# A change to a kernel

A Trainium2 kernel in Tile for eight cores. Each change is traced through the code before it is run; then its result is given, and at the end why.

## The inputs

From the reference program:

~~~python
D_MODEL = 1024
BATCH = 1
SEQ = 256
DEPTH = 1
MEM_LEN = 256
MEM_HEADS = 4
MEM_HEAD_DIM = D_MODEL // MEM_HEADS
A_HEADS = 8
A_HEAD_DIM = 64
A_WIDTH = A_HEADS * A_HEAD_DIM
MOBA_BLOCK = 256
MOBA_TOPK = 3
B_HEADS = 4
B_QK_DIM = 64
B_V_DIM = 2 * B_QK_DIM
B_QK_WIDTH = B_HEADS * 2 * B_QK_DIM
B_WIDTH = B_HEADS * B_V_DIM
MIX_WIDTH = A_WIDTH + B_WIDTH
IN_WIDTH = 3 * A_WIDTH + 2 * B_QK_WIDTH + B_WIDTH
IN_SPLITS = [A_WIDTH, 2 * A_WIDTH, 3 * A_WIDTH, 3 * A_WIDTH + B_QK_WIDTH, 3 * A_WIDTH + 2 * B_QK_WIDTH]
N_ATT_HEADS = A_HEADS + B_HEADS
REL_BUCKETS = 32
REL_MAX_DIST = 128
D_FF = -(-8 * D_MODEL // (3 * 256)) * 256
Q_BLOCK = 128
EPS = 1e-6
NEG_INF = -1e30
kernel_name = "hybrid_moba_diffattn_parallel_heads"
_drawn_inputs = setup_float32
def setup_float32(seed: int = 0) -> dict:
    key = jax.random.key(0)
    ks = jax.random.split(key, 24)
    f32 = jnp.float32
    def w(k, shape, fan_in):
        return jax.random.normal(k, shape, f32) * (fan_in ** -0.5)
    def gain(k, shape):
        return 1.0 + 0.02 * jax.random.normal(k, shape, f32)
    return {
        "x": jax.random.normal(ks[0], (BATCH, SEQ, D_MODEL), f32),
        "mem": jax.random.normal(ks[1], (BATCH, MEM_LEN, D_MODEL), f32),
        "mix_norm_g": gain(ks[2], (DEPTH, D_MODEL)),
        "w_in": w(ks[3], (DEPTH, D_MODEL, IN_WIDTH), D_MODEL),
        "moba_out_g": gain(ks[4], (DEPTH, A_WIDTH)),
        "diff_lambda": 0.1 * jax.random.normal(ks[5], (DEPTH, 4, B_QK_DIM), f32),
        "diff_subln_g": gain(ks[6], (DEPTH, B_V_DIM)),
        "w_out": w(ks[7], (DEPTH, MIX_WIDTH, D_MODEL), MIX_WIDTH),
        "rel_bias_table": 0.5 * jax.random.normal(ks[8], (REL_BUCKETS, N_ATT_HEADS), f32),
        "cross_norm_g": gain(ks[9], (DEPTH, D_MODEL)),
        "mem_norm_g": gain(ks[10], (DEPTH, D_MODEL)),
        "w_cq": w(ks[11], (DEPTH, D_MODEL, MEM_HEADS * MEM_HEAD_DIM), D_MODEL),
        "w_ck": w(ks[12], (DEPTH, D_MODEL, MEM_HEADS * MEM_HEAD_DIM), D_MODEL),
        "w_cv": w(ks[13], (DEPTH, D_MODEL, MEM_HEADS * MEM_HEAD_DIM), D_MODEL),
        "w_co": w(ks[14], (DEPTH, MEM_HEADS * MEM_HEAD_DIM, D_MODEL), MEM_HEADS * MEM_HEAD_DIM),
        "ffn_norm_g": gain(ks[15], (DEPTH, D_MODEL)),
        "w_gate": w(ks[16], (DEPTH, D_MODEL, D_FF), D_MODEL),
        "w_up": w(ks[17], (DEPTH, D_MODEL, D_FF), D_MODEL),
        "w_down": w(ks[18], (DEPTH, D_FF, D_MODEL), D_FF),
        "final_norm_g": gain(ks[19], (D_MODEL,)),
    }
def setup_float32(seed=0):
    import zlib
    import numpy as np
    out = dict(_drawn_inputs(seed))
    spreads = {}
    factors = {'moba_out_g': 5.146,
     'diff_subln_g': 5.799,
     'cross_norm_g': 8.0,
     'mem_norm_g': 8.0,
     'ffn_norm_g': 4.955,
     'final_norm_g': 2.853}
    for name, (base, spread) in spreads.items():
        noise = np.random.default_rng([zlib.crc32(name.encode()), seed]).standard_normal(out[name].shape)
        drawn = base * np.exp(spread * noise) if base else spread * noise
        out[name] = __import__('jax').numpy.asarray(drawn.astype(out[name].dtype))
    for name, factor in factors.items():
        out[name] = (out[name] * factor).astype(out[name].dtype)
    return out
def setup_inputs():
    return {k: jnp.asarray(v).astype(jnp.bfloat16) for k, v in setup_float32(0).items()}
~~~

## The kernel

This version passes the check below.

~~~python
import math
import ml_dtypes
import numpy as np
import concourse.bass as bass
from concourse import mybir
BF = mybir.dt.bfloat16
HF = mybir.dt.float16
F32 = mybir.dt.float32
Alu = mybir.AluOpType
Act = mybir.ActivationFunctionType
AX = mybir.AxisListType
ENG = mybir.EngineType
GROUPS = [list(range(8))]
ALL = ("core_a", "core_b", "hbm")
EPS = 1e-6
NEG = -1e30
LAMBDA_INIT = 0.8 - 0.6 * math.exp(0.0)
BUCKET_STARTS = list(range(17)) + [19, 21, 24, 27, 31, 35, 40, 46, 52, 59, 67, 77, 87, 99, 113]
FF = [(0, 128), (128, 128), (256, 96)]
def input_shard_spec():
    return {
        "w_in": (None, None, "hbm"),
        "moba_out_g": (None, ("core_a", "core_b")),
        "w_out": (None, None, ALL),
        "w_cq": (None, None, ("core_a", "core_b")),
        "w_ck": (None, None, ("core_a", "core_b")),
        "w_cv": (None, None, ("core_a", "core_b")),
        "w_co": (None, None, ALL),
        "cross_norm_g": (None, ALL),
        "ffn_norm_g": (None, ALL),
        "w_gate": (None, None, ALL),
        "w_up": (None, None, ALL),
        "w_down": (None, ALL, None),
    }
def _bucket_onehot():
    oh = np.zeros((33, 512), np.float32)
    for j in range(512):
        d = 255 - j
        if d < 0:
            oh[32, j] = 1.0
        else:
            oh[max(b for b, s in enumerate(BUCKET_STARTS) if d >= s), j] = 1.0
    return oh.astype(ml_dtypes.bfloat16)
def _identities():
    eye = np.eye(128, dtype=np.float32)
    return np.concatenate([eye, eye[::-1]], axis=1).astype(ml_dtypes.bfloat16)
def _row_group_ones():
    key = np.arange(128) // 8
    return (key[:, None] == key[None, :]).astype(np.float32)
def kernel(tc, ins, outs):
    nc = tc.nc
    c_ident = nc.inline_tensor(_identities(), name="c_ident")
    c_onehot = nc.inline_tensor(_bucket_onehot(), name="c_onehot")
    c_rows = nc.inline_tensor(_row_group_ones(), name="c_rows")
    w_in = ins["w_in"][0].rearrange("(k p) n -> p k n", p=128)
    def kpn(name):
        return ins[name][0].rearrange("(k p) n -> p k n", p=128)
    with (
        tc.sbuf_pool(name="sb", bufs=1) as sb,
        tc.psum_pool(name="ps", bufs=1) as ps,
    ):
        def tl(shape, dt, name):
            return sb.tile(shape, dt, name=name)
        def psf(name):
            return ps.tile([128, 512], F32, name=name, tag="mm", bufs=5)
        def psm(name, dt=HF):
            return ps.tile([128, 1024], dt, name=name, tag="mm", bufs=5)
        def psr(name):
            return ps.tile([128, 512], F32, name=name, tag="tr", bufs=2)
        def psb(name, dt=HF):
            return ps.tile([128, 1024], dt, name=name, tag="tr", bufs=2)
        all1 = [tl([128, 8, 128], HF, f"all1{t}") for t in range(2)]
        sa1 = tl([128, 8, 2], F32, "sa1")
        all2 = tl([128, 8, 128], HF, "all2")
        sa2 = tl([128, 8, 2], F32, "sa2")
        all3 = [tl([128, 8, 128], HF, f"all3{j}") for j in range(2)]
        all4 = [tl([128, 8, 128], HF, f"all4{t}") for t in range(2)]
        sa4 = tl([128, 8, 2], F32, "sa4")
        red = [[tl([128, 8, 64], BF, f"red{t}{n}") for n in range(2)] for t in range(2)]
        fin = [tl([128, 1024], BF, "fin0")] + [tl([64, 1024], BF, f"fin1{h}") for h in range(2)]
        shared = [*all1, sa1, all2, sa2, *all3, *all4, sa4, *red[0], *red[1], *fin]
        with (
            tc.collective(replica_groups=GROUPS, sems=17, shared_outs=[a[:] for a in shared]) as cc,
            tc.manual_schedule(engines={ENG.PE, ENG.DVE, ENG.Activation, ENG.SP, ENG.Pool}),
            nc.allow_low_precision("row statistics travel as fp16 shares"),
        ):
            body(tc, nc, cc, sb, ps, tl, psf, psb, psm, psr, ins, outs, c_ident, c_onehot, c_rows, w_in, kpn,
                 all1, sa1, all2, sa2, all3, all4, sa4, red, fin)
def body(tc, nc, cc, sb, ps, tl, psf, psb, psm, psr, ins, outs, c_ident, c_onehot, c_rows, w_in, kpn,
         all1, sa1, all2, sa2, all3, all4, sa4, red, fin):
    sem_no = iter(range(17))
    def gather(dst, src, rearrange=None, sizes=None, repeat="R p f -> S p R f"):
        sem = cc.sems[next(sem_no)]
        if rearrange is None:
            inc = cc.remote_dma_broadcast_einops(dst, src, remote_sem=sem, repeat=repeat, **({"sizes": sizes} if sizes else {}))
        else:
            inc = cc.remote_dma_broadcast_einops(dst, src, remote_sem=sem, rearrange=rearrange, **({"sizes": sizes} if sizes else {}))
        cc.wait_inc(sem, inc, acquire=[dst])
    def after(inst, *others):
        for o in others:
            tc.add_manual_dep(inst.ins, o.ins.name,
                              mybir.DependencyInfo(mybir.DependencyClass.Sync, mybir.DependencyReason.DATA),
                              reason="keep this load behind the exchange")
    warm = tl([128, 512], BF, "warm")
    nc.vector.memset(warm[:], 0.0)
    tabt = tl([33, 12], BF, "tabt")
    nc.vector.memset(tabt[32:33, :], NEG)
    mh = tl([128, 2], F32, "mh")
    nc.vector.memset(mh[:], -0.5)
    epst = tl([128, 1], F32, "epst")
    nc.vector.memset(epst[:], EPS)
    scr = tl([128, 4], F32, "scr")
    def preload(func, i):
        nc.scalar.activation(scr[:, i:i + 1], epst[:], func)
    def spare(name):
        return ps.tile([128, 512], F32, name=name, tag="wup", bufs=1)
    wup = [spare("wup")]
    def warmup(n, cols=512):
        for i in range(n):
            nc.tensor.matmul(wup[0][:, 0:cols], warm[:, 0:128], warm[:, 0:cols], start=True, stop=True)
    xt = [tl([128, 1024], BF, f"xt{t}") for t in range(2)]
    idj = tl([128, 256], BF, "idj")
    ident, flip = idj[:, 0:128], idj[:, 128:256]
    onehot = tl([33, 512], BF, "onehot")
    grA = tl([8, 128], BF, "grA")
    nc.sync.dma_start(out=xt[0][:], in_=ins["x"][0, 0:128, :])
    nc.scalar.dma_start(out=idj[:], in_=c_ident[:, :])
    nc.sync.dma_start(out=xt[1][:], in_=ins["x"][0, 128:256, :])
    nc.scalar.preload_act_table_set("natural_log_exp_and_others")
    nc.scalar.dma_start(out=tabt[0:32, :], in_=ins["rel_bias_table"][:, :])
    nc.scalar.dma_start(out=onehot[:], in_=c_onehot[:, :])
    nc.gpsimd.dma_start(out=grA[:], in_=ins["mix_norm_g"][0].rearrange("(k p) -> k p", p=128))
    grB = tl([12, 128], BF, "grB")
    lamb = tl([128, 256], BF, "lamb")
    nc.gpsimd.dma_start(out=grB[4:12, :], in_=ins["mem_norm_g"][0].rearrange("(k p) -> k p", p=128))
    nc.gpsimd.dma_start(out=grB[0:1, :], in_=ins["cross_norm_g"][:, :])
    nc.gpsimd.dma_start(out=grB[1:2, :], in_=ins["moba_out_g"][:, :])
    nc.gpsimd.dma_start(out=grB[2:3, :], in_=ins["diff_subln_g"][:, :])
    nc.gpsimd.dma_start(out=grB[3:4, :], in_=ins["ffn_norm_g"][:, :])
    nc.gpsimd.dma_start(out=lamb[:], in_=ins["diff_lambda"].rearrange("o a b -> o (a b)").broadcast_to([128, 256]))
    pid_s = nc.sync.partition_id()
    pair_s = pid_s // 2
    wq, wk, wv = (tl([128, 8, 128], BF, n) for n in ("wq", "wk", "wv"))
    nc.sync.dma_start(out=wq[:], in_=w_in[:, :, bass.ds(pair_s * 128, 128)])
    nc.sync.dma_start(out=wk[:], in_=w_in[:, :, bass.ds(pair_s * 128 + 512, 128)])
    pid_v = nc.vector.partition_id()
    half_v = pid_v % 2
    pid_p = nc.tensor.partition_id()
    ones_h = tl([128, 128], HF, "ones_h")
    nc.vector.memset(ones_h[:], 1.0)
    zer = tl([128, 8], F32, "zer")
    nc.vector.memset(zer[:], 0.0)
    ones_f = tl([128, 1], F32, "ones_f")
    nc.vector.memset(ones_f[:], 1.0)
    pay4 = [tl([128, 128], HF, f"pay4{t}") for t in range(2)]
    pay1 = [tl([128, 128], HF, f"pay1{t}") for t in range(2)]
    kinds = tl([128, 2], F32, "kinds")
    nc.vector.memset(kinds[:, 0:1], 0.0)
    nc.vector.memset(kinds[:, 1:2], 1.0)
    kind = tl([128, 1], F32, "kind")
    nc.vector.tensor_copy(kind[:], kinds[:, bass.ds(half_v, 1)])
    mhk = tl([128, 1], F32, "mhk")
    nc.vector.tensor_scalar(mhk[:], kind[:], -0.5, None, op0=Alu.mult)
    nkind = tl([128, 1], F32, "nkind")
    nc.vector.tensor_scalar(nkind[:], kind[:], -1.0, 1.0, op0=Alu.mult, op1=Alu.add)
    def power(dst, src, exponent, scale=1.0, bias=None):
        lg = tl([128, src.shape[1]], F32, "lg_" + dst.tensor.name)
        nc.scalar.activation(lg[:], src, Act.Ln, scale=scale, bias=0.0 if bias is None else bias)
        nc.scalar.activation(dst, lg[:], Act.Exp, scale=exponent)
    def mean_of_shares(out, sa, name, eps=EPS):
        n = sa.shape[1]
        j8 = tl([128, n], F32, name)
        nc.vector.scalar_tensor_tensor(j8[:], sa, eps / n, zer[:, 0:n], op0=Alu.add, op1=Alu.add, accum_out=out)
    warmup(3)
    junk = tl([128, 1024], BF, "junk")
    junkv = tl([128, 512], F32, "junkv")
    ss1 = tl([128, 2], F32, "ss1")
    r1 = tl([128, 2], F32, "r1")
    nc.scalar.activation(junk[:], xt[0][:], Act.Square, scale=1.0 / 32, accum_out=ss1[:, 0:1])
    nc.scalar.activation(junk[:], xt[1][:], Act.Square, scale=1.0 / 32, accum_out=ss1[:, 1:2])
    tabx = tl([33, 2, 4, 2], BF, "tabx")
    nc.vector.tensor_copy(tabx[:, :, :, 0], tabt[:, 0:8].rearrange("b (p m) -> b m p", m=2))
    nc.vector.tensor_copy(tabx[:, :, :, 1], tabt[:, 8:12].unsqueeze(1).broadcast_to([33, 2, 4]))
    tabs = tl([33, 2], BF, "tabs")
    nc.vector.tensor_copy(tabs[:].unsqueeze(2), tabx[:].rearrange("b m p k -> b m (p k)")[:, :, bass.ds(pid_v, 1)])
    def raw_transposes(src, tps, t, ks=range(8)):
        for k in ks:
            nc.tensor.transpose(tps[k // 4][:, (k % 4) * 256 + t * 128:(k % 4) * 256 + (t + 1) * 128],
                                src[t][:, k * 128:(k + 1) * 128], ident)
    def evac_scaled(dst, tps, g, parts):
        for eng, kk, a, b in parts:
            v_ = tps[kk][:, a * 256:b * 256].rearrange("p (k q) -> p k q", q=256)
            if eng == "v":
                nc.vector.tensor_tensor(dst[:, kk * 4 + a:kk * 4 + b, :], v_,
                                        g[:, kk * 4 + a:kk * 4 + b].unsqueeze(2).broadcast_to([128, b - a, 256]), op=Alu.mult)
            else:
                for k in range(a, b):
                    nc.scalar.activation(dst[:, kk * 4 + k, :], tps[kk][:, k * 256:(k + 1) * 256], Act.Copy,
                                         scale=g[:, kk * 4 + k:kk * 4 + k + 1])
    xT = tl([128, 8, 256], HF, "xT")
    tps = [psb(f"xtp{kk}", BF) for kk in range(2)]
    raw_transposes(xt, tps, 0)
    warmup(1)
    bps = [psf(f"bps{i}") for i in range(2)]
    for i in range(2):
        nc.tensor.matmul(bps[i][0:2, 0:256], tabs[:], onehot[:, i * 256:(i + 1) * 256], start=True, stop=True)
    gpa = psf("gpa")
    nc.tensor.matmul(gpa[:, 0:8], grA[:], ident[0:8, 0:8], start=True, stop=True)
    raw_transposes(xt, tps, 1)
    brow = tl([2, 512], BF, "brow")
    nc.vector.tensor_copy(brow[:, 0:256], bps[0][0:2, 0:256])
    nc.scalar.copy(brow[:, 256:512], bps[1][0:2, 0:256])
    gA = tl([128, 8], F32, "gA")
    nc.vector.tensor_copy(gA[:], gpa[:, 0:8])
    bias = [tl([128, 256], BF, f"bias{m}") for m in range(2)]
    for m in range(2):
        b0 = brow[m:m + 1, 0:384]
        (nc.sync, nc.gpsimd)[m].dma_start(out=bias[m][:], in_=bass.AP(b0.tensor, b0.offset, [list(b0.ap[0]), [1, 128], [1, 256]]))
    power(r1[:], ss1[:], -0.5, bias=epst[:])
    evac_scaled(xT, tps, gA, [("v", 0, 0, 2), ("a", 1, 0, 4), ("v", 0, 2, 4)])
    nc.sync.dma_start(out=wv[:], in_=w_in[:, :, bass.ds(pair_s * 128 + 1024, 128)])
    wo = tl([128, 8, 128], BF, "wo")
    nc.sync.dma_start(out=wo[:], in_=kpn("w_out"))
    memt = [tl([128, 1024], BF, f"memt{t}") for t in range(2)]
    for t in range(2):
        nc.sync.dma_start(out=memt[t][:], in_=ins["mem"][0, t * 128:(t + 1) * 128, :])
    wck = tl([128, 8, 256], BF, "wck")
    nc.sync.dma_start(out=wck[:], in_=kpn("w_ck"))
    wcq = tl([128, 8, 256], BF, "wcq")
    nc.sync.dma_start(out=wcq[:], in_=kpn("w_cq"))
    lprod = tl([128, 2, 64], F32, "lprod")
    lv = lamb[:].rearrange("p (a b d) -> p a b d", a=2, b=2)
    nc.gpsimd.tensor_tensor(lprod[:], lv[:, :, 0, :], lv[:, :, 1, :], op=Alu.mult)
    r1dg = tl([128, 2, 128], HF, "r1dg")
    for t in range(2):
        nc.vector.tensor_scalar(r1dg[:, t, :], ident, r1[:, t:t + 1], None, op0=Alu.mult)
    lsum = tl([128, 2], F32, "lsum")
    nc.vector.reduce_sum(lsum[:], lprod[:], axis=AX.X)
    ident_h = tl([128, 128], HF, "ident_h")
    nc.vector.tensor_copy(ident_h[:], ident)
    warmup(3)
    p_q = psf("p_q")
    for i, k in enumerate((0, 1, 4, 5, 2, 3, 6, 7)):
        nc.tensor.matmul(p_q[:, 0:256], wq[:, k, :], xT[:, k, :], start=(i == 0), stop=(i == 7))
    r1p = psf("r1p")
    nc.tensor.matmul(r1p[:, 0:256], ones_h[:], r1dg[:].rearrange("p t q -> p (t q)"), start=True, stop=True)
    r1b = tl([128, 256], F32, "r1b")
    nc.scalar.copy(r1b[:], r1p[:, 0:256])
    mixer = tl([128, 2, 2, 128], HF, "mixer")
    nc.gpsimd.tensor_copy(mixer[:, 0, 0, :], ident)
    nc.scalar.activation(mixer[:, 0, 1, :], ident, Act.Copy, scale=kind[:])
    lexp = tl([128, 2], F32, "lexp")
    nc.scalar.activation(lexp[:], lsum[:], Act.Exp)
    p_k = psf("p_k")
    for k in range(8):
        nc.tensor.matmul(p_k[:, 0:256], wk[:, k, :], xT[:, k, :], start=(k == 0), stop=(k == 7))
    warmup(1)
    gpb = psf("gpb")
    nc.tensor.matmul(gpb[:, 0:12], grB[:], ident[0:12, 0:12], start=True, stop=True)
    qT = tl([128, 256], HF, "qT")
    nc.vector.scalar_tensor_tensor(qT[:], p_q[:, 0:256], 0.125, r1b[:], op0=Alu.mult, op1=Alu.mult)
    kT = tl([128, 256], HF, "kT")
    nc.vector.tensor_tensor(kT[:], p_k[:, 0:256], r1b[:], op=Alu.mult)
    nlam = tl([128, 1], F32, "nlam")
    nc.vector.scalar_tensor_tensor(nlam[:], lexp[:, 1:2], LAMBDA_INIT, lexp[:, 0:1], op0=Alu.subtract, op1=Alu.subtract)
    mix = tl([128, 2], F32, "mix")
    nc.vector.tensor_scalar(mix[:, 0:1], nlam[:], kind[:], None, op0=Alu.mult)
    nc.vector.tensor_scalar(mix[:, 1:2], nlam[:], kind[:], nkind[:], op0=Alu.mult, op1=Alu.add)
    for i in range(2):
        nc.scalar.activation(mixer[:, 1, i, :], ident, Act.Copy, scale=mix[:, i:i + 1])
    gB = tl([128, 12], F32, "gB")
    nc.vector.tensor_copy(gB[:], gpb[:, 0:12])
    g_cross, g_ffn, g_mem = gB[:, 0:1], gB[:, 3:4], gB[:, 4:12]
    g_head = tl([128, 1], F32, "g_head")
    g_sub = tl([128, 1], F32, "g_sub")
    nc.gpsimd.tensor_scalar(g_sub[:], gB[:, 2:3], 1.0 - LAMBDA_INIT, kind[:], op0=Alu.mult, op1=Alu.mult)
    nc.gpsimd.tensor_scalar(g_head[:], gB[:, 1:2], nkind[:], g_sub[:], op0=Alu.mult, op1=Alu.add)
    units = [(m, t) for t in range(2) for m in range(2)]
    nmx = tl([128, 4], F32, "nmx")
    sm = tl([128, 4], F32, "sm")
    rs = tl([128, 4], F32, "rs")
    pr = tl([128, 4, 256], HF, "pr")
    dgs = tl([128, 4, 256], HF, "dgs")
    S = [psf(f"S{m}{t}") for m, t in units]
    for t in range(2):
        n = (t + 1) * 128
        for m in range(2):
            nc.tensor.matmul(S[2 * t + m][:, 0:n], qT[m * 64:(m + 1) * 64, t * 128:(t + 1) * 128], kT[m * 64:(m + 1) * 64, 0:n],
                             start=True, stop=False)
        for m in range(2):
            nc.tensor.matmul(S[2 * t + m][:, 0:n], flip, bias[m][:, 256 - n:256], start=False, stop=True)
    v = tl([128, 2, 128], HF, "v")
    p_v = psf("p_v")
    for t in range(2):
        for k in range(8):
            nc.tensor.matmul(p_v[:, t * 128:(t + 1) * 128], xT[:, k, t * 128:(t + 1) * 128], wv[:, k, :], start=(k == 0), stop=(k == 7))
    def softmax_rows(i, n):
        nc.vector.tensor_reduce(nmx[:, i:i + 1], S[i][:, 0:n], axis=AX.X, op=Alu.max, negate=True)
        nc.scalar.activation(pr[:, i, 0:n], S[i][:, 0:n], Act.Exp, bias=nmx[:, i:i + 1], accum_out=sm[:, i:i + 1])
    def mixers(t):
        nc.vector.reciprocal(rs[:, 2 * t:2 * t + 2], sm[:, 2 * t:2 * t + 2])
        for m in range(2):
            nc.vector.tensor_scalar(dgs[:, 2 * t + m, :], mixer[:, m, :, :].rearrange("p a b -> p (a b)"), rs[:, 2 * t + m:2 * t + m + 1], None, op0=Alu.mult)
    T = []
    def transposed(t):
        tT = [psf(f"tT{t}{kb}") for kb in range(t + 1)]
        for kb in range(t + 1):
            for m in range(2):
                nc.tensor.matmul(tT[kb][:, 0:256], pr[:, 2 * t + m, kb * 128:(kb + 1) * 128], dgs[:, 2 * t + m, :],
                                 start=(m == 0), stop=(m == 1))
        T.append(tl([128, t + 1, 2, 128], HF, f"T{t}"))
        return tT
    od = []
    def outputs(t):
        o_ = psf(f"od{t}")
        for i in range(2):
            for kb in range(t + 1):
                nc.tensor.matmul(o_[:, i * 64:(i + 1) * 64], T[t][:, kb, i, :], v[:, kb, i * 64:(i + 1) * 64], start=(kb == 0), stop=(kb == t))
        od.append(o_)
    ssd = tl([128, 2], F32, "ssd")
    lgd = tl([128, 1], F32, "lgd")
    rd = tl([128, 2], F32, "rd")
    odn = tl([128, 2, 128], HF, "odn")
    def squares(t):
        nc.scalar.activation(junk[:, t * 128:(t + 1) * 128], od[t][:, 0:128], Act.Square, scale=128 ** -0.5, accum_out=ssd[:, t:t + 1])
        if t == 0:
            nc.scalar.activation(lgd[:], ssd[:, 0:1], Act.Ln, bias=epst[:])
        else:
            power(rd[:, 1:2], ssd[:, 1:2], mhk[:], bias=epst[:])
    oT = []
    def scaled_heads(t):
        nc.vector.tensor_scalar(odn[:, t, :], od[t][:, 0:128], rd[:, t:t + 1], None, op0=Alu.mult)
        oT.append(psm(f"odT{t}"))
        nc.tensor.transpose(oT[t][:, 0:128], odn[:, t, :], ident_h[:])
    def send_heads(t):
        e = nc.vector.tensor_scalar(pay1[t][:], oT[t][:, 0:128], g_head[:], None, op0=Alu.mult)
        gather(all1[t][:], pay1[t][:])
        return e
    ssm = tl([128, 2, 2], F32, "ssm")
    def mem_squares(eng, t, i):
        half = memt[t][:, i * 512:(i + 1) * 512]
        if eng == "a":
            nc.scalar.activation(junk[:, i * 512:(i + 1) * 512], half, Act.Square, scale=1.0 / 32, accum_out=ssm[:, t, i:i + 1])
        else:
            nc.vector.scalar_tensor_tensor(junkv[:], half, 1.0 / 1024, half, op0=Alu.mult, op1=Alu.mult, accum_out=ssm[:, t, i:i + 1])
    softmax_rows(0, 128)
    softmax_rows(1, 128)
    softmax_rows(2, 256)
    softmax_rows(3, 256)
    mixers(0)
    nc.scalar.activation(v[:, 0, :], p_v[:, 0:128], Act.Copy, scale=r1[:, 0:1])
    tT0 = transposed(0)
    mixers(1)
    nc.scalar.copy(T[0][:].rearrange("p a b c -> p (a b c)"), tT0[0][:, 0:256])
    nc.scalar.activation(v[:, 1, :], p_v[:, 128:256], Act.Copy, scale=r1[:, 1:2])
    warmup(1, 256)
    outputs(0)
    squares(0)
    mem_squares("v", 0, 0)
    tT1 = transposed(1)
    nc.vector.tensor_copy(T[1][:, 0, :, :].rearrange("p b c -> p (b c)"), tT1[0][:, 0:256])
    nc.scalar.copy(T[1][:, 1, :, :].rearrange("p b c -> p (b c)"), tT1[1][:, 0:256])
    nc.scalar.activation(rd[:, 0:1], lgd[:], Act.Exp, scale=mhk[:])
    outputs(1)
    squares(1)
    gather(sa1[:], ssd[:])
    mtps = [psb(f"mtp{kk}", BF) for kk in range(2)]
    mT = tl([128, 8, 256], HF, "mT")
    raw_transposes(memt, mtps, 0, range(4, 8))
    scaled_heads(0)
    raw_transposes(memt, mtps, 0, range(4))
    e1a = send_heads(0)
    raw_transposes(memt, mtps, 1, (4, 5, 6, 7, 0, 1, 2, 3))
    va = tl([128, 2], F32, "va")
    ra = tl([128, 2], F32, "ra")
    radg = tl([128, 2, 128], HF, "radg")
    evac_scaled(mT, mtps, g_mem, [("a", 1, 0, 1)])
    scaled_heads(1)
    nc.vector.tensor_reduce(va[:], sa1[:, 0:8:2, :].rearrange("p h t -> p t h"), axis=AX.X, op=Alu.add)
    power(ra[:], va[:], -0.5, scale=0.25, bias=epst[:])
    evac_scaled(mT, mtps, g_mem, [("a", 1, 1, 4)])
    warmup(1)
    p_kc = [psf("p_kc0"), spare("p_kc1")]
    KS = (4, 5, 6, 7, 0, 1, 2, 3)
    def keys(a, b):
        for i in range(a, b):
            k = KS[i]
            for j in range(2):
                nc.tensor.matmul(p_kc[j][:, 0:256], wck[:, k, j * 128:(j + 1) * 128], mT[:, k, :], start=(i == 0), stop=(i == 7))
    keys(0, 1)
    e1 = send_heads(1)
    for t in range(2):
        nc.vector.tensor_scalar(radg[:, t, :], ident, ra[:, t:t + 1], None, op0=Alu.mult)
    wcv = tl([128, 8, 256], BF, "wcv")
    after(nc.sync.dma_start(out=wcv[:], in_=kpn("w_cv")), e1)
    wg = tl([128, 8, 352], BF, "wg")
    wu = tl([128, 8, 352], BF, "wu")
    evac_scaled(mT, mtps, g_mem, [("v", 0, 0, 2)])
    pb = [psf(f"pb{t}") for t in range(2)]
    for t in range(2):
        nc.tensor.matmul(pb[t][:, 0:128], xt[t][:, bass.ds(pid_p * 128, 128)], ident, start=True, stop=False)
    pa = [psf(f"pa{t}") for t in range(2)]
    rap = psf("rap")
    x1T = tl([128, 2, 128], HF, "x1T")
    vm_ = tl([128, 2], F32, "vm_")
    rm = tl([128, 2], F32, "rm")
    pay2 = tl([128, 4, 2, 128], HF, "pay2")
    pas = tl([128, 256], F32, "pas")
    rab = tl([128, 256], F32, "rab")
    def heads_out(t):
        for h in range(4):
            nc.tensor.matmul(pa[t][:, 0:128], wo[:, h, :], all1[t][:, 2 * h, :], start=(h == 0), stop=(h == 3))
        for h in range(4):
            nc.tensor.matmul(pb[t][:, 0:128], wo[:, 4 + h, :], all1[t][:, 2 * h + 1, :], start=False, stop=(h == 3))
    def x1_columns(t):
        r = slice(t * 128, (t + 1) * 128)
        nc.vector.tensor_tensor(pas[:, r], pa[t][:, 0:128], rab[:, r], op=Alu.mult)
        nc.vector.tensor_tensor(x1T[:, t, :], pas[:, r], pb[t][:, 0:128], op=Alu.add)
    nc.tensor.matmul(rap[:, 0:256], ones_h[:], radg[:].rearrange("p t q -> p (t q)"), start=True, stop=True)
    nc.scalar.copy(rab[:], rap[:, 0:256])
    heads_out(0)
    keys(1, 4)
    heads_out(1)
    x1_columns(0)
    mem_squares("a", 0, 1)
    e2b = nc.scalar.activation(pay2[:, :, 0, :], x1T[:, 0, :].unsqueeze(1).broadcast_to([128, 4, 128]), Act.Copy, scale=g_cross)
    evac_scaled(mT, mtps, g_mem, [("v", 0, 2, 4)])
    x1_columns(1)
    e2 = nc.vector.tensor_scalar(pay2[:, :, 1, :], x1T[:, 1, :].unsqueeze(1).broadcast_to([128, 4, 128]), g_cross, None, op0=Alu.mult)
    gather(all2[:], pay2[:].rearrange("p a b q -> p (a b) q"), rearrange="R p S f -> S p R f")
    sq2 = tl([128, 2, 128], F32, "sq2")
    nc.scalar.activation(sq2[:], x1T[:], Act.Square, scale=0.5)
    keys(4, 8)
    p_sq = psf("p_sq")
    for t in range(2):
        nc.tensor.matmul(p_sq[:, t:t + 1], sq2[:, t, :], ones_f[:], start=True, stop=True)
    ss2 = tl([128, 2], F32, "ss2")
    nc.vector.tensor_copy(ss2[:], p_sq[:, 0:2])
    gather(sa2[:], ss2[:])
    mem_squares("a", 1, 0)
    mem_squares("a", 1, 1)
    nc.vector.scalar_tensor_tensor(vm_[:], ssm[:, :, 0], EPS, ssm[:, :, 1], op0=Alu.add, op1=Alu.add)
    power(rm[:], vm_[:], -0.5)
    wco = tl([128, 4, 2, 128], BF, "wco")
    after(nc.sync.dma_start(out=wco[:], in_=ins["w_co"][0].rearrange("(h p j) n -> p h j n", p=128, j=2)), e2, e2b)
    nc.sync.dma_start(out=wg[:, 0:4, :], in_=kpn("w_gate")[:, 0:4, :])
    nc.sync.dma_start(out=wg[:, 4:8, :], in_=kpn("w_gate")[:, 4:8, :])
    for i in range(2):
        nc.sync.dma_start(out=wu[:, i * 4:(i + 1) * 4, :], in_=kpn("w_up")[:, i * 4:(i + 1) * 4, :])
    vc = tl([128, 2, 256], HF, "vc")
    p_vc = [psf(f"p_vc{t}") for t in range(2)]
    def mem_values(t, ks=range(8)):
        for k in ks:
            nc.tensor.matmul(p_vc[t][:, 0:256], mT[:, k, t * 128:(t + 1) * 128], wcv[:, k, :], start=(k == 0), stop=(k == 7))
    mem_values(0, range(3))
    rmdg = tl([128, 2, 128], HF, "rmdg")
    for t in range(2):
        nc.vector.tensor_scalar(rmdg[:, t, :], ident, rm[:, t:t + 1], None, op0=Alu.mult)
    rmp = psf("rmp")
    nc.tensor.matmul(rmp[:, 0:256], ones_h[:], rmdg[:].rearrange("p t q -> p (t q)"), start=True, stop=True)
    rmb = tl([128, 256], F32, "rmb")
    nc.scalar.copy(rmb[:], rmp[:, 0:256])
    kc = tl([128, 2, 256], HF, "kc")
    for j in range(2):
        nc.vector.tensor_tensor(kc[:, j, :], p_kc[j][:, 0:256], rmb[:], op=Alu.mult)
    wup[0] = spare("wup2")
    mem_values(0, range(3, 8))
    nc.scalar.activation(vc[:, 0, :], p_vc[0][:, 0:256], Act.Copy, scale=rm[:, 0:1])
    v2 = tl([128, 1], F32, "v2")
    mean_of_shares(v2[:], sa2[:, :, bass.ds(half_v, 1)].rearrange("p r o -> p (r o)"), "j82", eps=256 * EPS)
    r2s = tl([128, 1], F32, "r2s")
    qc = tl([128, 2, 128], HF, "qc")
    p_qc = [psf(f"p_qc{j}") for j in range(2)]
    for j in range(2):
        for k in range(8):
            nc.tensor.matmul(p_qc[j][:, 0:128], wcq[:, k, j * 128:(j + 1) * 128], all2[:, k, :], start=(k == 0), stop=(k == 7))
        if j == 0:
            nc.scalar.copy(qc[:, 0, :], p_qc[0][:, 0:128])
            power(r2s[:], v2[:], -0.5)
        else:
            nc.vector.tensor_copy(qc[:, 1, :], p_qc[1][:, 0:128])
    mem_values(1, range(3))
    sc = psf("sc")
    for j in range(2):
        nc.tensor.matmul(sc[:, 0:256], qc[:, j, :], kc[:, j, :], start=(j == 0), stop=(j == 1))
    nmc = tl([128, 1], F32, "nmc")
    nc.vector.tensor_reduce(nmc[:], sc[:, 0:256], axis=AX.X, op=Alu.max, negate=True)
    nms = tl([128, 1], F32, "nms")
    nc.vector.tensor_tensor(nms[:], nmc[:], r2s[:], op=Alu.mult)
    pc = tl([128, 256], HF, "pc")
    smc = tl([128, 1], F32, "smc")
    nc.scalar.activation(pc[:], sc[:, 0:256], Act.Exp, bias=nms[:], scale=r2s[:], accum_out=smc[:])
    mem_values(1, range(3, 8))
    nc.vector.tensor_scalar(vc[:, 1, :], p_vc[1][:, 0:256], rm[:, 1:2], None, op0=Alu.mult)
    rsc = tl([128, 1], F32, "rsc")
    nc.vector.reciprocal(rsc[:], smc[:])
    dgc = tl([128, 128], HF, "dgc")
    nc.vector.tensor_scalar(dgc[:], ident, rsc[:], None, op0=Alu.mult)
    pcT = tl([128, 2, 128], HF, "pcT")
    tC = [psb(f"tC{kb}") for kb in range(2)]
    for kb in range(2):
        nc.tensor.transpose(tC[kb][:, 0:128], pc[:, kb * 128:(kb + 1) * 128], ident_h[:])
    rsp = psf("rsp")
    nc.tensor.matmul(rsp[:, 0:128], ones_h[:], dgc[:], start=True, stop=True)
    nc.scalar.copy(pcT[:, 0, :], tC[0][:, 0:128])
    nc.vector.tensor_copy(pcT[:, 1, :], tC[1][:, 0:128])
    rsb = tl([128, 128], F32, "rsb")
    nc.scalar.copy(rsb[:], rsp[:, 0:128])
    pay3 = [tl([128, 128], HF, f"pay3{j}") for j in range(2)]
    vcj = vc[:].rearrange("p t (d j) -> p t j d", j=2)
    ocs = [psf(f"oc{j}") for j in range(2)]
    e3s = []
    for j in range(2):
        for kb in range(2):
            nc.tensor.matmul(ocs[j][:, 0:128], vcj[:, kb, j, :], pcT[:, kb, :], start=(kb == 0), stop=(kb == 1))
        e3s.append(nc.vector.tensor_tensor(pay3[j][:], ocs[j][:, 0:128], rsb[:], op=Alu.mult))
        gather(all3[j][:], pay3[j][:])
    e3, e3b = e3s
    sel = tl([128, 2, 512], HF, "sel")
    nc.vector.memset(sel[:], 0.0)
    nc.vector.tensor_copy(sel[:, :, bass.ds(pid_v * 64, 64)], ident.rearrange("p (n f) -> p n f", n=2))
    preload(Act.Silu, 1)
    px2 = [psf(f"px2{t}") for t in range(2)]
    for t in range(2):
        nc.tensor.matmul(px2[t][:, 0:128], ident_h[:], x1T[:, t, :], start=True, stop=False)
    warmup(7)
    for j in range(2):
        for t in range(2):
            for h in range(4):
                nc.tensor.matmul(px2[t][:, 0:128], wco[:, h, j, :], all3[j][:, 2 * h + t, :],
                                 start=False, stop=(j == 1 and h == 3))
    x2T = tl([128, 2, 128], HF, "x2T")
    sq4 = tl([128, 2, 128], F32, "sq4")
    e4 = nc.vector.tensor_scalar(pay4[0][:], px2[0][:, 0:128], g_ffn, None, op0=Alu.mult)
    e4b = nc.scalar.activation(pay4[1][:], px2[1][:, 0:128], Act.Copy, scale=g_ffn)
    for t in range(2):
        gather(all4[t][:], pay4[t][:])
    nc.scalar.activation(sq4[:, 1, :], px2[1][:, 0:128], Act.Square, scale=1.0 / 32)
    nc.scalar.activation(sq4[:, 0, :], px2[0][:, 0:128], Act.Square, scale=1.0 / 32)
    for t in range(2):
        nc.vector.tensor_copy(x2T[:, t, :], px2[t][:, 0:128])
    p_s4 = psr("p_s4")
    for t in (1, 0):
        nc.tensor.matmul(p_s4[:, t:t + 1], sq4[:, t, :], ones_f[:], start=True, stop=True)
    ss4s = tl([128, 2], F32, "ss4s")
    nc.vector.tensor_copy(ss4s[:], p_s4[:, 0:2])
    gather(sa4[:], ss4s[:])
    wdn = tl([128, 3, 1024], BF, "wdn")
    after(nc.sync.dma_start(out=wdn[:, 0:2, :], in_=ins["w_down"][0, 0:256, :].rearrange("(k p) n -> p k n", p=128)), e4, e4b)
    nc.sync.dma_start(out=wdn[0:96, 2, :], in_=ins["w_down"][0, 256:352, :])
    rowg = tl([128, 128], F32, "rowg")
    nc.sync.dma_start(out=rowg[:], in_=c_rows[:, :])
    g4 = tl([128, 128], BF, "g4")
    nc.sync.dma_start(out=g4[:], in_=ins["final_norm_g"].rearrange("(q f) -> q f", q=8).unsqueeze(0).broadcast_to([16, 8, 128]))
    pds = [[[psf(f"pd{t}{n}")] for n in range(2)] for t in range(2)]
    pds[1][1].append(spare("pd11b"))
    for t in range(2):
        for n in range(2):
            for h, pd in enumerate(pds[t][n]):
                m = 512 // len(pds[t][n])
                nc.tensor.matmul(pd[:, 0:m], x2T[:, t, :], sel[:, n, h * m:(h + 1) * m], start=True, stop=False)
    hid = tl([128, 2, 352], BF, "hid")
    part = tl([128, 2, 2, 512], BF, "part")
    r3 = [tl([128, 1], F32, f"r3{t}") for t in range(2)]
    pgu = [[None, None], [None, None]]
    def gate_up(t, i):
        w = (wg, wu)[i]
        p = pgu[t][i] = psr(f"p{'gu'[i]}{t}")
        for k in range(8):
            nc.tensor.matmul(p[:, 0:352], all4[t][:, k, :], w[:, k, :], start=(k == 0), stop=(k == 7))
    def norm3(t):
        v3 = tl([128, 1], F32, f"v3{t}")
        mean_of_shares(v3[:], sa4[:, :, t], f"j83{t}")
        nc.gpsimd.tensor_tensor(r3[t][:], v3[:], mh[:, 0:1], op=Alu.pow)
    def act(t):
        pg, pu = pgu[t]
        sg = tl([128, 352], F32, f"sg{t}")
        nc.scalar.activation(sg[:], pg[:, 0:352], Act.Silu, scale=r3[t][:])
        nc.vector.scalar_tensor_tensor(hid[:, t, :], pu[:, 0:352], r3[t][:], sg[:], op0=Alu.mult, op1=Alu.mult)
    hTs = []
    def flip_hidden(t):
        hp = psm(f"hp{t}", BF)
        for i, (f0, fn) in enumerate(FF):
            nc.tensor.transpose(hp[0:fn, i * 128:(i + 1) * 128], hid[:, t, f0:f0 + fn], ident)
        hT = tl([128, 3, 128], BF, f"hT{t}")
        nc.vector.tensor_copy(hT[:, 0:2, :].rearrange("p a b -> p (a b)"), hp[:, 0:256])
        nc.vector.tensor_copy(hT[0:96, 2, :], hp[0:96, 256:384])
        hTs.append(hT)
    wdq = wdn[:].rearrange("p i (q n f) -> p i n q f", q=8, n=2)
    def down(t, n):
        last = t == 1 and n == 1
        for h, pd in enumerate(pds[t][n]):
            m = 512 // len(pds[t][n])
            nq = m // 64
            for i, (f0, fn) in enumerate(FF):
                nc.tensor.matmul(pd[:, 0:m].rearrange("p (q f) -> p q f", f=64), hTs[t][0:fn, i, :],
                                 wdq[0:fn, i, n, h * nq:(h + 1) * nq, :], start=False, stop=(i == 2))
            dst = part[:, t, n, h * m:(h + 1) * m]
            if n == 0 or (last and h == 0):
                nc.vector.tensor_copy(dst, pd[:, 0:m])
            else:
                nc.scalar.copy(dst, pd[:, 0:m])
        gather(red[t][n][:], part[:, t, n, :], rearrange="R (S a) (q f) -> S (a q) R f", sizes={"q": 8, "a": 16})
    norm3(0)
    gate_up(0, 0)
    gate_up(0, 1)
    act(0)
    norm3(1)
    gate_up(1, 0)
    flip_hidden(0)
    gate_up(1, 1)
    act(1)
    preload(Act.Abs_reciprocal_sqrt, 2)
    down(0, 0)
    flip_hidden(1)
    down(0, 1)
    down(1, 0)
    down(1, 1)
    ss4 = [tl([128, 1], F32, f"ss4{t}") for t in range(2)]
    r4 = [tl([128, 1], F32, f"r4{t}") for t in range(2)]
    xg = [tl([128, 128], F32, f"xg{t}") for t in range(2)]
    y = [tl([128, 128], BF, f"y{t}") for t in range(2)]
    x3 = [psf(f"x3{t}") for t in range(2)]
    def fold(t, n):
        for r in range(8):
            nc.tensor.matmul(x3[t][:, n * 64:(n + 1) * 64], ident, red[t][n][:, r, :], start=(r == 0), stop=(r == 7))
    def finish(t):
        nc.scalar.activation(junk[:, 0:128], x3[t][:, 0:128], Act.Square, scale=1.0 / 32, accum_out=ss4[t][:])
        nc.vector.tensor_tensor(xg[t][:], x3[t][:, 0:128], g4[:], op=Alu.mult)
        ssr = psf(f"ssr{t}")
        nc.tensor.matmul(ssr[:, 0:1], rowg[:], ss4[t][:], start=True, stop=True)
        nc.scalar.activation(r4[t][:], ssr[:, 0:1], Act.Abs_reciprocal_sqrt, bias=epst[:])
        nc.scalar.activation(y[t][:], xg[t][:], Act.Copy, scale=r4[t][:])
        pieces = [(fin[0], slice(0, 128))] if t == 0 else [(fin[1 + h], slice(h * 64, (h + 1) * 64)) for h in range(2)]
        for dst, rows in pieces:
            gather(dst[:], y[t][rows, :], repeat="R (a q) f -> S (R a) (q f)", sizes={"q": 8})
    for t in range(2):
        for n in range(2):
            fold(t, n)
        finish(t)
    nc.sync.dma_start(out=outs[0][0, 0:128, :], in_=fin[0][:])
    for h in range(2):
        nc.sync.dma_start(out=outs[0][0, 128:256, :].rearrange("(r h a) f -> h r a f", r=8, h=2)[h], in_=fin[1 + h][:])
~~~

## The check

Each version is built for the chip and then run in the instruction-level simulator with its race detector on. The run must end, and the outputs must be finite and agree with the reference within bounds. A version can fail by a data race, a semaphore race, a deadlock, NaN or inf, wrong values, a read of memory that it has not written, or a refusal by the build. The simulator fills memory that was never written with NaN and refuses most reads of bytes that still belong to an earlier tile. Tile gives a tile its slot at its first write; tiles of one tag take their slots in the order in which the code first writes them, while other ready work may be reordered; a deadlock over slots is found when the kernel is built.

## Change 1, to the kernel above

~~~diff
--- before.py
+++ after.py
@@ -226,8 +226,8 @@
         nc.sync.dma_start(out=memt[t][:], in_=ins["mem"][0, t * 128:(t + 1) * 128, :])
     wck = tl([128, 8, 256], BF, "wck")
     nc.sync.dma_start(out=wck[:], in_=kpn("w_ck"))
-    wcq = tl([128, 8, 256], BF, "wcq")
-    nc.sync.dma_start(out=wcq[:], in_=kpn("w_cq"))
+    wcv = tl([128, 8, 256], BF, "wcv")
+    nc.sync.dma_start(out=wcv[:], in_=kpn("w_cv"))
     lprod = tl([128, 2, 64], F32, "lprod")
     lv = lamb[:].rearrange("p (a b d) -> p a b d", a=2, b=2)
     nc.gpsimd.tensor_tensor(lprod[:], lv[:, :, 0, :], lv[:, :, 1, :], op=Alu.mult)
@@ -361,6 +361,7 @@
     nc.vector.tensor_copy(T[1][:, 0, :, :].rearrange("p b c -> p (b c)"), tT1[0][:, 0:256])
     nc.scalar.copy(T[1][:, 1, :, :].rearrange("p b c -> p (b c)"), tT1[1][:, 0:256])
     nc.scalar.activation(rd[:, 0:1], lgd[:], Act.Exp, scale=mhk[:])
+    mem_squares("v", 1, 0)
     outputs(1)
     squares(1)
     gather(sa1[:], ssd[:])
@@ -373,12 +374,15 @@
     raw_transposes(memt, mtps, 1, (4, 5, 6, 7, 0, 1, 2, 3))
     va = tl([128, 2], F32, "va")
     ra = tl([128, 2], F32, "ra")
+    vm_ = tl([128, 2], F32, "vm_")
+    rm = tl([128, 2], F32, "rm")
     radg = tl([128, 2, 128], HF, "radg")
-    evac_scaled(mT, mtps, g_mem, [("a", 1, 0, 1)])
+    rmdg = tl([128, 2, 128], HF, "rmdg")
+    mem_squares("a", 1, 1)
     scaled_heads(1)
     nc.vector.tensor_reduce(va[:], sa1[:, 0:8:2, :].rearrange("p h t -> p t h"), axis=AX.X, op=Alu.add)
     power(ra[:], va[:], -0.5, scale=0.25, bias=epst[:])
-    evac_scaled(mT, mtps, g_mem, [("a", 1, 1, 4)])
+    mem_squares("a", 0, 1)
     warmup(1)
     p_kc = [psf("p_kc0"), spare("p_kc1")]
     KS = (4, 5, 6, 7, 0, 1, 2, 3)
@@ -387,60 +391,65 @@
             k = KS[i]
             for j in range(2):
                 nc.tensor.matmul(p_kc[j][:, 0:256], wck[:, k, j * 128:(j + 1) * 128], mT[:, k, :], start=(i == 0), stop=(i == 7))
-    keys(0, 1)
     e1 = send_heads(1)
     for t in range(2):
         nc.vector.tensor_scalar(radg[:, t, :], ident, ra[:, t:t + 1], None, op0=Alu.mult)
-    wcv = tl([128, 8, 256], BF, "wcv")
-    after(nc.sync.dma_start(out=wcv[:], in_=kpn("w_cv")), e1)
+    wcq = tl([128, 8, 256], BF, "wcq")
+    after(nc.sync.dma_start(out=wcq[:], in_=kpn("w_cq")), e1)
     wg = tl([128, 8, 352], BF, "wg")
     wu = tl([128, 8, 352], BF, "wu")
-    evac_scaled(mT, mtps, g_mem, [("v", 0, 0, 2)])
+    nc.vector.tensor_tensor(vm_[:], ssm[:, :, 0], ssm[:, :, 1], op=Alu.add)
+    evac_scaled(mT, mtps, g_mem, [("v", 0, 0, 1)])
     pb = [psf(f"pb{t}") for t in range(2)]
     for t in range(2):
         nc.tensor.matmul(pb[t][:, 0:128], xt[t][:, bass.ds(pid_p * 128, 128)], ident, start=True, stop=False)
     pa = [psf(f"pa{t}") for t in range(2)]
     rap = psf("rap")
     x1T = tl([128, 2, 128], HF, "x1T")
-    vm_ = tl([128, 2], F32, "vm_")
-    rm = tl([128, 2], F32, "rm")
     pay2 = tl([128, 4, 2, 128], HF, "pay2")
     pas = tl([128, 256], F32, "pas")
     rab = tl([128, 256], F32, "rab")
+    rmb = tl([128, 256], F32, "rmb")
     def heads_out(t):
         for h in range(4):
             nc.tensor.matmul(pa[t][:, 0:128], wo[:, h, :], all1[t][:, 2 * h, :], start=(h == 0), stop=(h == 3))
         for h in range(4):
             nc.tensor.matmul(pb[t][:, 0:128], wo[:, 4 + h, :], all1[t][:, 2 * h + 1, :], start=False, stop=(h == 3))
-    def x1_columns(t):
+    def scaled_part(t):
         r = slice(t * 128, (t + 1) * 128)
         nc.vector.tensor_tensor(pas[:, r], pa[t][:, 0:128], rab[:, r], op=Alu.mult)
-        nc.vector.tensor_tensor(x1T[:, t, :], pas[:, r], pb[t][:, 0:128], op=Alu.add)
+    def whole(t):
+        nc.vector.tensor_tensor(x1T[:, t, :], pas[:, t * 128:(t + 1) * 128], pb[t][:, 0:128], op=Alu.add)
     nc.tensor.matmul(rap[:, 0:256], ones_h[:], radg[:].rearrange("p t q -> p (t q)"), start=True, stop=True)
     nc.scalar.copy(rab[:], rap[:, 0:256])
     heads_out(0)
-    keys(1, 4)
     heads_out(1)
-    x1_columns(0)
-    mem_squares("a", 0, 1)
-    e2b = nc.scalar.activation(pay2[:, :, 0, :], x1T[:, 0, :].unsqueeze(1).broadcast_to([128, 4, 128]), Act.Copy, scale=g_cross)
-    evac_scaled(mT, mtps, g_mem, [("v", 0, 2, 4)])
-    x1_columns(1)
+    evac_scaled(mT, mtps, g_mem, [("a", 1, 0, 4)])
+    power(rm[:], vm_[:], -0.5, bias=epst[:])
+    scaled_part(0)
+    evac_scaled(mT, mtps, g_mem, [("v", 0, 1, 2)])
+    whole(0)
+    scaled_part(1)
+    e2b = nc.vector.tensor_scalar(pay2[:, :, 0, :], x1T[:, 0, :].unsqueeze(1).broadcast_to([128, 4, 128]), g_cross, None, op0=Alu.mult)
+    whole(1)
     e2 = nc.vector.tensor_scalar(pay2[:, :, 1, :], x1T[:, 1, :].unsqueeze(1).broadcast_to([128, 4, 128]), g_cross, None, op0=Alu.mult)
     gather(all2[:], pay2[:].rearrange("p a b q -> p (a b) q"), rearrange="R p S f -> S p R f")
+    evac_scaled(mT, mtps, g_mem, [("v", 0, 2, 4)])
+    for t in range(2):
+        nc.vector.tensor_scalar(rmdg[:, t, :], ident, rm[:, t:t + 1], None, op0=Alu.mult)
     sq2 = tl([128, 2, 128], F32, "sq2")
     nc.scalar.activation(sq2[:], x1T[:], Act.Square, scale=0.5)
-    keys(4, 8)
+    keys(0, 6)
     p_sq = psf("p_sq")
     for t in range(2):
         nc.tensor.matmul(p_sq[:, t:t + 1], sq2[:, t, :], ones_f[:], start=True, stop=True)
+    rmp = psf("rmp")
+    nc.tensor.matmul(rmp[:, 0:256], ones_h[:], rmdg[:].rearrange("p t q -> p (t q)"), start=True, stop=True)
+    nc.scalar.copy(rmb[:], rmp[:, 0:256])
     ss2 = tl([128, 2], F32, "ss2")
     nc.vector.tensor_copy(ss2[:], p_sq[:, 0:2])
     gather(sa2[:], ss2[:])
-    mem_squares("a", 1, 0)
-    mem_squares("a", 1, 1)
-    nc.vector.scalar_tensor_tensor(vm_[:], ssm[:, :, 0], EPS, ssm[:, :, 1], op0=Alu.add, op1=Alu.add)
-    power(rm[:], vm_[:], -0.5)
+    keys(6, 8)
     wco = tl([128, 4, 2, 128], BF, "wco")
     after(nc.sync.dma_start(out=wco[:], in_=ins["w_co"][0].rearrange("(h p j) n -> p h j n", p=128, j=2)), e2, e2b)
     nc.sync.dma_start(out=wg[:, 0:4, :], in_=kpn("w_gate")[:, 0:4, :])
@@ -452,20 +461,11 @@
     def mem_values(t, ks=range(8)):
         for k in ks:
             nc.tensor.matmul(p_vc[t][:, 0:256], mT[:, k, t * 128:(t + 1) * 128], wcv[:, k, :], start=(k == 0), stop=(k == 7))
-    mem_values(0, range(3))
-    rmdg = tl([128, 2, 128], HF, "rmdg")
-    for t in range(2):
-        nc.vector.tensor_scalar(rmdg[:, t, :], ident, rm[:, t:t + 1], None, op0=Alu.mult)
-    rmp = psf("rmp")
-    nc.tensor.matmul(rmp[:, 0:256], ones_h[:], rmdg[:].rearrange("p t q -> p (t q)"), start=True, stop=True)
-    rmb = tl([128, 256], F32, "rmb")
-    nc.scalar.copy(rmb[:], rmp[:, 0:256])
+    mem_values(0, range(5))
     kc = tl([128, 2, 256], HF, "kc")
     for j in range(2):
         nc.vector.tensor_tensor(kc[:, j, :], p_kc[j][:, 0:256], rmb[:], op=Alu.mult)
     wup[0] = spare("wup2")
-    mem_values(0, range(3, 8))
-    nc.scalar.activation(vc[:, 0, :], p_vc[0][:, 0:256], Act.Copy, scale=rm[:, 0:1])
     v2 = tl([128, 1], F32, "v2")
     mean_of_shares(v2[:], sa2[:, :, bass.ds(half_v, 1)].rearrange("p r o -> p (r o)"), "j82", eps=256 * EPS)
     r2s = tl([128, 1], F32, "r2s")
@@ -479,10 +479,12 @@
             power(r2s[:], v2[:], -0.5)
         else:
             nc.vector.tensor_copy(qc[:, 1, :], p_qc[1][:, 0:128])
-    mem_values(1, range(3))
+    mem_values(0, range(5, 8))
+    mem_values(1, range(1))
     sc = psf("sc")
     for j in range(2):
         nc.tensor.matmul(sc[:, 0:256], qc[:, j, :], kc[:, j, :], start=(j == 0), stop=(j == 1))
+    nc.scalar.activation(vc[:, 0, :], p_vc[0][:, 0:256], Act.Copy, scale=rm[:, 0:1])
     nmc = tl([128, 1], F32, "nmc")
     nc.vector.tensor_reduce(nmc[:], sc[:, 0:256], axis=AX.X, op=Alu.max, negate=True)
     nms = tl([128, 1], F32, "nms")
@@ -490,7 +492,7 @@
     pc = tl([128, 256], HF, "pc")
     smc = tl([128, 1], F32, "smc")
     nc.scalar.activation(pc[:], sc[:, 0:256], Act.Exp, bias=nms[:], scale=r2s[:], accum_out=smc[:])
-    mem_values(1, range(3, 8))
+    mem_values(1, range(1, 8))
     nc.vector.tensor_scalar(vc[:, 1, :], p_vc[1][:, 0:256], rm[:, 1:2], None, op0=Alu.mult)
     rsc = tl([128, 1], F32, "rsc")
     nc.vector.reciprocal(rsc[:], smc[:])
~~~

### Trace

1. The hunks in order.
- The `wcq` load in the early SP group becomes the `wcv` load, with the same shape and bytes.
- `mem_squares("v", 1, 0)` enters before `outputs(1)`: DVE, `junkv`, `ssm[:, 1, 0]`.
- `vm_`, `rm`, `rmdg` are created earlier. The ACT evacuations of `mtps[1]` give way to `mem_squares("a", 1, 1)` and `("a", 0, 1)`.
- `keys(0, 1)` goes. `wcq` now loads behind `e1`. `vm_` becomes a plain add. `mT` evacuation is re-cut. `rmb` moves up, and `x1_columns` splits into `scaled_part` and `whole`.
- `keys(1, 4)` goes. The `e2b` write of `pay2` moves from ACT to DVE. `rmdg`, `rmp`, `rmb` move before `ss2`, and keys run as (0,6) and (6,8).
- Later, `mem_values(0)` splits at 5, `mem_values(1)` splits at 1, and the `vc[:, 0, :]` copy moves after `sc`.

2. Names and first writers. `wcv` is written by the SP DMA in the early group and first read in `mem_values(0, range(5))`. `wcq` is created after `send_heads(1)` and first read in the `p_qc` loop. Neither name is defined twice, and the old definitions of `vm_`, `rm`, `rmdg`, `rmb` are removed. SBUF bytes do not change, since each tile keeps its shape.

3. Statistics of `mem`. Does `vm_` read four written columns? `ssm[:, 0, 0]` comes from `mem_squares("v", 0, 0)`, `ssm[:, 1, 0]` from the new DVE call, `ssm[:, 1, 1]` and `ssm[:, 0, 1]` from the two ACT calls. All four precede `nc.vector.tensor_tensor(vm_[:], ssm[:, :, 0], ssm[:, :, 1], op=Alu.add)`. The later calls for (1,0), (1,1) and (0,1) are gone, so none is counted twice. EPS left the add, and `power(rm[:], vm_[:], -0.5, bias=epst[:])` restores it inside the Ln. The value is (mean+EPS)^-0.5 as before.

4. Scratch of these squares. `junkv` is written only by DVE. `junk[:, 512:1024]` and `junk[:, 0:256]` are written only by ACT here. The `accum_out` targets are separate columns. The result consumed on the other engine, `ssm` from ACT into DVE, is a tracked tile dependence. Nothing is unordered.

5. Coverage of `mT`. The parts are v(0,0,1) giving k=0, a(1,0,4) giving k=4..7, v(0,1,2) giving k=1, and v(0,2,4) giving k=2,3. That is all eight. For the one-column part, `v_` is [128,1,256], the gain `[128, 1, 256]` broadcast, and dst `mT[:, 0:1, :]`; the shapes match. The DVE reads bank `mtps[0]` and ACT reads bank `mtps[1]`, so the two readers sit in different banks. In each the only PE writes are the transposes, all earlier.

6. Are the keys fed in time? `KS` is 4,5,6,7,0,1,2,3. `keys(0, 6)` reads k=4,5,6,7,0,1. Its writers are the ACT part and DVE parts (0,0,1) and (0,1,2), all traced before it. `keys(6, 8)` reads k=2,3, written by v(0,2,4) before `rmdg`. `start=(i == 0)` falls in the first call and `stop=(i == 7)` in the second, one group per bank. Between them PE writes `p_sq` and `rmp`, other tiles and so other banks; as the Trainium skill's PSUM page has it, `first_mm` clears bits only in its own bank. The group survives.

7. Slots of "mm", five of them. First-write order near the change is `od1`, `odT0`, `odT1`, `pb0`, `pb1`, `rap`, `pa0`, `pa1`, `p_kc0`, `p_sq`, `rmp`, `p_vc0`, `p_qc0`, `p_qc1`, `p_vc1`, `sc`. When `pa1` is written the live set is `pb0`, `pb1`, `rap`, `pa0`, `pa1`, which is exactly five. Can `od1`, `odT0` and `odT1` block them? They are freed by `scaled_heads(1)` and `send_heads(0)/(1)` on DVE, which need only PE work before `pb`. `p_kc0` is a sixth: does it get a slot? `rap` is freed by `nc.scalar.copy(rab[:], ...)`. On ACT that copy stands behind `power(ra)` and `mem_squares("a", 0, 1)`, none of which wait for keys. It gets one.

8. `p_sq` and `rmp`. `p_sq` needs `sq2`, which needs `x1T` complete. By then `whole(0)`, `whole(1)` and both `scaled_part` calls have read `pa` and `pb`, freeing four. `rmp` likewise has room.

9. The long tail. `p_kc0` lives until `kc`. At `p_vc1` the set is at worst `p_kc0`, `p_vc0`, `p_qc0`, `p_qc1`, `p_vc1`, again five. `sc` would be the sixth, but its first matmul reads `qc[:, 0, :]`, which requires the `p_qc0` copy done, and `kc[:, 0, :]`, which requires `p_kc0` read. `sc` therefore has two free slots. `p_vc0` is released by ACT after `mem_values(0, range(5, 8))`, which PE issues before `sc`. `rsp` follows with `p_vc1` and `sc` draining. No cycle.

10. Tag "wup", one slot. `p_kc1` is first written in `keys(0, 6)`; the former tenant's last write is `warmup(1)` just before `p_kc` is created. Does any warmup use `wup[0]` between? None until `wup[0] = spare("wup2")`, whose first write is `warmup(7)`, after `kc` has read `p_kc1`. Tag "tr": `mtps[0]` holds its slot to v(0,2,4) and `mtps[1]` to a(1,0,4), and the next claimant is `tC`, far later.

11. Engine queues for a circular wait. ACT: the mtps[1] evacuation, `power(rm)`, `sq2`, the `rmb` copy. DVE: `vm_`, evac 0, `scaled_part(0)`, evac 1, `whole(0)`, `scaled_part(1)`, `pay2` part 0, `whole(1)`, `pay2` part 1, evac 2-3, `rmdg`, `ss2`. PE: `pb`, `rap`, heads, `keys(0, 6)`, `p_sq`, `rmp`, `keys(6, 8)`. `rmdg` waits for `rm`, which waits for `vm_`, earlier on DVE. `ss2` waits for `p_sq`, which waits for `sq2`, which waits for `whole(1)`. Each edge points to earlier work. On the later ACT queue, the `vc[:, 0, :]` copy waits for PE work issued before `sc`, and the Exp waits for `nms`. It stays acyclic.

12. SP queue. `wcq` now waits for `e1` as `wcv` did, and `wco` waits for `e2` and `e2b`, both returned instructions. DVE's early `mem_squares("v", 1, 0)` waits for `memt[1]`, whose DMA stands behind `wv` and `wo` and the bias load that needs only `brow`. It completes without later DVE work.

13. Legality and split adds. `scaled_part` takes one PSUM input (`pa`) and `rab` in SBUF; `whole` takes `pas` and one PSUM input (`pb`). Under the Trainium skill's PSUM page at most one tensor input may come from PSUM, which holds. `pas` is written before each `whole`. The `pay2` part 0 op is a `tensor_scalar` with a [128,1] fp32 pointer and an SBUF broadcast source, like its part 1 twin. The two-SBUF-input add on `ssm` starts both inputs in quadrant 0, so no hang clause.

14. Exchanges. The gather order is still `sa1`, `all1[0]`, `all1[1]`, `all2`, `sa2`, so `next(sem_no)` gives each the same semaphore. Both halves of `pay2` are written before `gather(all2...)`, and `ssd` is complete before `gather(sa1...)`. No shared buffer gains a second write.

15. Weighing. The riskiest new access is the late first write of `p_kc0` as sixth tile beside `pb`, `pa`, `rap`; the `rab` copy, issued without waiting for any key, closes it. Every moved read has its writer earlier and the arithmetic is preserved, so a pass is forecast.

Verdict before the run: it passes the check (chance of passing: 91 in 100).

### Result

The version passed the check.

## Why change 1 passed

A near version read memory that it had not written, or went out of bounds:

~~~text
concourse.bass_interp.WorkerFailure: Worker process crashed during simulation: 1 (exit code 1), 2 (exit code 1), 3 (exit code 1), 5 (exit code 1), 6 (exit code 1), 8 (exit code 1)
Worker 1 raised RuntimeError: Attempt to read data for sbuf tensor mT_402 (id: 94) accessed memory that's uninitialized
(The other workers' errors are in this exception's `raised`, and on stderr.)
~~~

From that version to this one:

~~~diff
--- before.py
+++ after.py
@@ -424,5 +424,4 @@
     nc.scalar.copy(rab[:], rap[:, 0:256])
     heads_out(0)
-    keys(0, 1)
     heads_out(1)
     evac_scaled(mT, mtps, g_mem, [("a", 1, 0, 4)])
@@ -441,5 +440,5 @@
     sq2 = tl([128, 2, 128], F32, "sq2")
     nc.scalar.activation(sq2[:], x1T[:], Act.Square, scale=0.5)
-    keys(1, 6)
+    keys(0, 6)
     p_sq = psf("p_sq")
     for t in range(2):
~~~

The place most easily broken is the first read of `mT`. `KS` begins with 4, so the first trip of `keys` reads `mT[:, 4, :]`. After the change the only writer of column 4 is `evac_scaled(mT, mtps, g_mem, [("a", 1, 0, 4)])`, printed after `heads_out(1)`. In this version the first call is `keys(0, 6)`, after that line and after the DVE parts that write columns 0 and 1; it reads columns 4, 5, 6, 7, 0, 1. `keys(6, 8)` reads 2 and 3, written by `("v", 0, 2, 4)`.

The near version called `keys(0, 1)` between `heads_out(0)` and `heads_out(1)`, before the ACT evacuation. Its message names `mT` as "memory that's uninitialized", which fits that read. The message prints no column; column 4 follows from `KS`.

The passing kernel also had `keys(0, 1)` early, but `evac_scaled(mT, mtps, g_mem, [("a", 1, 0, 1)])` stood before it, and the change removes that line.

The deciding rule comes from the check's text and the message: a matmul's read traced before any write of those bytes has no writer to wait for, and the simulator refuses it.

On a chip. No chip run of this version is shown, and a pass in the simulator leaves that open.

The trace in hindsight. The forecast was right. Step 6 decided it: it lists the `KS` order and the writer of every column before each `keys` call. Step 5 gives the full coverage of `mT`.

Step 7 is false on the releases: "are freed by scaled_heads(1) and send_heads(0)/(1) on DVE, which need only PE work before `pb`". `od1` is also read by `squares(1)` on ACT, and `scaled_heads(1)` needs `rd[:, 1:2]`, written by ACT's `power`. That ACT work is traced before `pb`, so the step's end stands.

Step 15 ranks the slot of `p_kc0` as the riskiest access, while the near version's run broke at the first read of `mT`. The result settles the slot doubts of steps 7 to 10 and the queue order of step 11, for the build and the simulator.

To carry over. When evacuations into a tile are regrouped and its consumer loop reads columns in a permuted order, check for each consumer call that the writer of every column it reads stands earlier in the code, beginning with the first index of the permutation.
